# Packing the first weight chunk, the transposed activations and the norm gains into contiguous per-k-tile head loads, with buffers re-placed to suit

A Trainium2 kernel in raw Bass, reviewed for correctness before it was run.

## The reference

~~~python
import math
import jax, jax.numpy as jnp
from jax import lax
import numpy as np
D_MODEL = 1024
BATCH = 1
SEQ = 256
DEPTH = 1
HEAD_DIM = 64
MOBA_HEADS = 8
SB_HEADS = 8
MOBA_WIDTH = MOBA_HEADS * HEAD_DIM
SB_WIDTH = SB_HEADS * HEAD_DIM
MOBA_BLOCK = 256
MOBA_TOPK = 3
MOBA_Q_CHUNK = 16
SB_Q_BLOCK = 128
MEM_TOKENS = 256
X_HEADS = 4
X_HEAD_DIM = 128
X_WIDTH = X_HEADS * X_HEAD_DIM
D_FF = 4 * D_MODEL
IN_COLS = 3 * MOBA_WIDTH + 3 * SB_WIDTH + 2 * D_MODEL
RMS_EPS = 1e-6
NEG = -1e30
kernel_name = "hybrid_moba_stickbreak_gated_block"
def rmsnorm(x, g):
    x32 = x.astype(jnp.float32)
    y = x32 * lax.rsqrt(jnp.mean(x32 * x32, axis=-1, keepdims=True) + RMS_EPS)
    return (y * g.astype(jnp.float32)).astype(x.dtype)
def split_heads(t, n):
    B, S, _ = t.shape
    return t.reshape(B, S, n, -1).transpose(0, 2, 1, 3)
def merge_heads(t):
    B, H, S, dh = t.shape
    return t.transpose(0, 2, 1, 3).reshape(B, S, H * dh)
def alibi_slopes(n_heads):
    return jnp.asarray([2.0 ** (-8.0 * (h + 1) / n_heads) for h in range(n_heads)], dtype=jnp.float32)
def moba_attention(q, k, v):
    B, H, S, dh = q.shape
    scale = dh ** -0.5
    nb = -(-S // MOBA_BLOCK)
    pad = nb * MOBA_BLOCK - S
    kp = jnp.pad(k, ((0, 0), (0, 0), (0, pad), (0, 0)))
    vp = jnp.pad(v, ((0, 0), (0, 0), (0, pad), (0, 0)))
    kb = kp.reshape(B, H, nb, MOBA_BLOCK, dh)
    vb = vp.reshape(B, H, nb, MOBA_BLOCK, dh)
    k_mean = jnp.mean(kb.astype(jnp.float32), axis=3)
    slopes = alibi_slopes(H)
    topk = min(MOBA_TOPK, nb)
    nc = S // MOBA_Q_CHUNK
    q_chunks = q.reshape(B, H, nc, MOBA_Q_CHUNK, dh).transpose(2, 0, 1, 3, 4)
    bi = jnp.arange(B)[:, None, None, None]
    hi = jnp.arange(H)[None, :, None, None]
    blk_ar = jnp.arange(MOBA_BLOCK)
    def chunk(args):
        c, qx = args
        start = c * MOBA_Q_CHUNK
        t = (start + jnp.arange(MOBA_Q_CHUNK)).astype(jnp.int32)
        blk = start // MOBA_BLOCK
        qx32 = qx.astype(jnp.float32)
        gate = jnp.einsum('bhqd,bhnd->bhqn', qx32, k_mean)
        gate = jnp.where(jnp.arange(nb) < blk, gate, NEG)
        _, idx = lax.top_k(gate, topk)
        valid = idx < blk
        k_sel = kb[bi, hi, idx]
        v_sel = vb[bi, hi, idx]
        s_sel = jnp.einsum('bhqd,bhqnkd->bhqnk', qx, k_sel).astype(jnp.float32) * scale
        k_pos = idx[..., None] * MOBA_BLOCK + blk_ar
        dist = (t[None, None, :, None, None] - k_pos).astype(jnp.float32)
        s_sel = s_sel - slopes[None, :, None, None, None] * dist
        s_sel = jnp.where(valid[..., None], s_sel, NEG).reshape(B, H, MOBA_Q_CHUNK, topk * MOBA_BLOCK)
        k_own = lax.dynamic_slice_in_dim(kp, blk * MOBA_BLOCK, MOBA_BLOCK, axis=2)
        v_own = lax.dynamic_slice_in_dim(vp, blk * MOBA_BLOCK, MOBA_BLOCK, axis=2)
        own_pos = blk * MOBA_BLOCK + blk_ar
        d_own = (t[:, None] - own_pos[None, :]).astype(jnp.float32)
        s_own = jnp.einsum('bhqd,bhkd->bhqk', qx, k_own).astype(jnp.float32) * scale
        s_own = s_own - slopes[None, :, None, None] * d_own
        s_own = jnp.where(own_pos[None, :] <= t[:, None], s_own, NEG)
        p = jax.nn.softmax(jnp.concatenate([s_sel, s_own], axis=-1), axis=-1)
        p_sel = p[..., :topk * MOBA_BLOCK].reshape(B, H, MOBA_Q_CHUNK, topk, MOBA_BLOCK).astype(v.dtype)
        p_own = p[..., topk * MOBA_BLOCK:].astype(v.dtype)
        return (jnp.einsum('bhqnk,bhqnkd->bhqd', p_sel, v_sel)
                + jnp.einsum('bhqk,bhkd->bhqd', p_own, v_own))
    out = lax.map(chunk, (jnp.arange(nc, dtype=jnp.int32), q_chunks))
    return out.transpose(1, 2, 0, 3, 4).reshape(B, H, S, dh)
def stick_breaking_attention(q, k, v):
    B, H, S, dh = q.shape
    scale = dh ** -0.5
    outs = []
    for start in range(0, S, SB_Q_BLOCK):
        end = start + SB_Q_BLOCK
        qx = q[:, :, start:end]
        kx = k[:, :, :end]
        vx = v[:, :, :end]
        z = jnp.einsum('bhqd,bhkd->bhqk', qx, kx).astype(jnp.float32) * scale
        t = start + jnp.arange(SB_Q_BLOCK)
        s = jnp.arange(end)
        causal = s[None, :] < t[:, None]
        sp = jnp.where(causal, jax.nn.softplus(z), 0.0)
        log_rest = lax.cumsum(sp, axis=3, reverse=True) - sp
        a = jnp.where(causal, jnp.exp(jax.nn.log_sigmoid(z) - log_rest), 0.0)
        outs.append(jnp.einsum('bhqk,bhkd->bhqd', a.astype(v.dtype), vx))
    return jnp.concatenate(outs, axis=2)
def cross_attention(h, mem_n, w_q, w_kv, w_o):
    q = split_heads(h @ w_q, X_HEADS)
    kv = mem_n @ w_kv
    k = split_heads(kv[..., :X_WIDTH], X_HEADS)
    v = split_heads(kv[..., X_WIDTH:], X_HEADS)
    s = jnp.einsum('bhqd,bhkd->bhqk', q, k).astype(jnp.float32) * (X_HEAD_DIM ** -0.5)
    p = jax.nn.softmax(s, axis=-1).astype(v.dtype)
    return merge_heads(jnp.einsum('bhqk,bhkd->bhqd', p, v)) @ w_o
def setup_inputs(seed: int = 0) -> dict:
    key = jax.random.key(seed)
    ks = jax.random.split(key, 20)
    def w(k, shape, fan_in):
        return jax.random.normal(k, shape, jnp.float32) * (fan_in ** -0.5)
    def gain(k, shape):
        return 1.0 + 0.02 * jax.random.normal(k, shape, jnp.float32)
    L = DEPTH
    return {
        "x": jax.random.normal(ks[0], (BATCH, SEQ, D_MODEL), jnp.float32),
        "mem": jax.random.normal(ks[1], (BATCH, MEM_TOKENS, D_MODEL), jnp.float32),
        "g_mix": gain(ks[2], (L, D_MODEL)),
        "w_in": w(ks[3], (L, D_MODEL, IN_COLS), D_MODEL),
        "w_br_moba": w(ks[4], (L, MOBA_WIDTH, D_MODEL), MOBA_WIDTH),
        "w_br_sb": w(ks[5], (L, SB_WIDTH, D_MODEL), SB_WIDTH),
        "w_out": w(ks[6], (L, D_MODEL, D_MODEL), D_MODEL),
        "g_cross": gain(ks[7], (L, D_MODEL)),
        "g_mem": gain(ks[8], (L, D_MODEL)),
        "w_xq": w(ks[9], (L, D_MODEL, X_WIDTH), D_MODEL),
        "w_xkv": w(ks[10], (L, D_MODEL, 2 * X_WIDTH), D_MODEL),
        "w_xo": w(ks[11], (L, X_WIDTH, D_MODEL), X_WIDTH),
        "g_mlp": gain(ks[12], (L, D_MODEL)),
        "w_up": w(ks[13], (L, D_MODEL, D_FF), D_MODEL),
        "w_down": w(ks[14], (L, D_FF, D_MODEL), D_FF),
        "g_final": gain(ks[15], (D_MODEL,)),
    }
def reference(x, mem, g_mix, w_in, w_br_moba, w_br_sb, w_out, g_cross, g_mem,
              w_xq, w_xkv, w_xo, g_mlp, w_up, w_down, g_final):
    o1 = 3 * MOBA_WIDTH
    o2 = o1 + 3 * SB_WIDTH
    o3 = o2 + D_MODEL
    for l in range(DEPTH):
        h = rmsnorm(x, g_mix[l])
        proj = h @ w_in[l]
        qa = split_heads(proj[..., 0:MOBA_WIDTH], MOBA_HEADS)
        ka = split_heads(proj[..., MOBA_WIDTH:2 * MOBA_WIDTH], MOBA_HEADS)
        va = split_heads(proj[..., 2 * MOBA_WIDTH:o1], MOBA_HEADS)
        qb = split_heads(proj[..., o1:o1 + SB_WIDTH], SB_HEADS)
        kbh = split_heads(proj[..., o1 + SB_WIDTH:o1 + 2 * SB_WIDTH], SB_HEADS)
        vbh = split_heads(proj[..., o1 + 2 * SB_WIDTH:o2], SB_HEADS)
        gate_a = jax.nn.sigmoid(proj[..., o2:o3])
        gate_b = jax.nn.sigmoid(proj[..., o3:])
        y_a = merge_heads(moba_attention(qa, ka, va)) @ w_br_moba[l]
        y_b = merge_heads(stick_breaking_attention(qb, kbh, vbh)) @ w_br_sb[l]
        x = x + (gate_a * y_a + gate_b * y_b) @ w_out[l]
        x = x + cross_attention(rmsnorm(x, g_cross[l]), rmsnorm(mem, g_mem[l]),
                                w_xq[l], w_xkv[l], w_xo[l])
        u = rmsnorm(x, g_mlp[l]) @ w_up[l]
        x = x + jnp.square(jax.nn.relu(u)) @ w_down[l]
    return rmsnorm(x, g_final)
_drawn_inputs = setup_inputs
def setup_inputs(seed=0):
    import zlib
    import numpy as np
    out = dict(_drawn_inputs(seed))
    spreads = {}
    factors = {'g_mix': 5.273, 'g_cross': 8.0, 'g_mem': 8.0, 'g_mlp': 9.989, 'g_final': 8.056}
    for name, (base, spread) in spreads.items():
        noise = np.random.default_rng([zlib.crc32(name.encode()), seed]).standard_normal(out[name].shape)
        drawn = base * np.exp(spread * noise) if base else spread * noise
        out[name] = __import__('jax').numpy.asarray(drawn.astype(out[name].dtype))
    for name, factor in factors.items():
        out[name] = (out[name] * factor).astype(out[name].dtype)
    return out
~~~

## The kernel before

This version passed the check below.

Parts that the change does not touch are left out, as marked.

~~~python
import concourse.bass as bass
from concourse import mybir
from contextlib import ExitStack
P = 128
def weight_chunks(width, xw, d, ff):
    qkv, at = 3 * width, {}
    cols = [("w_in", 0, 8, base + 256 * j, 256) for base in (0, qkv) for j in range(4)]
    cols += [("w_in", 4 * j, 4, base, 512) for base in (2 * width, qkv + 2 * width) for j in range(2)]
    at["gate"] = len(cols)
    cols += [("w_in", 0, 8, 2 * qkv + 256 * j, 256) for j in range(2 * d // 256)]
    mem_k = [("w_xkv", 0, 8, 256 * j, 256) for j in range(2)]
    mem_v = [("w_xkv", 4 * j, 4, xw, 512) for j in range(2)]
    at["mem_k0"] = len(cols)
    cols += [mem_k[0]]
    at["branch"] = len(cols)
    cols += [(w, 0, 4, 512 * n, 512) for n in range(2) for w in ("w_br_moba", "w_br_sb")]
    at["out"] = len(cols)
    cols += [("w_out", 2 * j, 2, 0, 1024) for j in range(4)]
    at["mem_k1"], at["mem_v0"], at["xq"], at["mem_v1"] = (len(cols) + j for j in (0, 1, 2, 4))
    cols += [mem_k[1], mem_v[0]] + [("w_xq", 0, 8, 256 * j, 256) for j in range(2)] + [mem_v[1]]
    at["xo"] = len(cols)
    cols += [("w_xo", 2 * j, 2, 0, 1024) for j in range(2)]
    at["up"] = len(cols)
    pairs = ff // 256
    up = [("w_up", 0, 8, 256 * i, 256) for i in range(pairs)]
    down = [("w_down", 2 * i, 2, 0, d) for i in range(pairs)]
    cols += [up[0]]
    for i in range(1, pairs):
        cols += [up[i], down[i - 1]]
    cols += [down[-1]]
    return cols, at
def hybrid_layer(nc, x, xT, mem, memT, gains, g_final, weights, ff, out):
    fp32, f32r = mybir.dt.float32, mybir.dt.float32r
    ACT, ALU = mybir.ActivationFunctionType, mybir.AluOpType
    AX = mybir.AxisListType.X
    SEQ, D = x.shape[1], x.shape[2]
    TOK = SEQ // P
    KT = D // P
    HEADS, DH = 8, 64
    WIDTH = HEADS * DH
    XH, XDH = 4, 128
    XW = XH * XDH
    RING, RAW = 4, 6
    CH = 2048
    PAIRS = ff // (2 * P)
    EPS, NEG = 1e-6, -1e30
    assert (SEQ, TOK, KT) == (256, 2, 8)
    chunks, at_chunk = weight_chunks(WIDTH, XW, D, ff)
    GATE0, BR0, OUT0, XQ0, XO0, UP0 = (at_chunk[n] for n in ("gate", "branch", "out", "xq", "xo", "up"))
    MK = [at_chunk["mem_k0"], at_chunk["mem_k1"]]
    MV = [at_chunk["mem_v0"], at_chunk["mem_v1"]]
    LOOP0 = UP0 + 3
    LAST = len(chunks) - 1
    BODY = 12
    PEEL = (LAST - LOOP0) % BODY
    LOOP0 += PEEL
    ITERS = (LAST - LOOP0) // BODY
    assert (BODY % RING, BODY % RAW, PEEL % 4) == (0, 0, 0) and LAST == UP0 + 2 * PAIRS - 1
    X_PIECES = [(0, 1), (1, 2), (2, 4), (4, 6), (6, 8)]
    PIECES = [(0, *p) for p in X_PIECES] + [(1, k, k + 2) for k in range(0, 8, 2)] + [(2, 0, 4), (2, 4, 8)]
    def piece_no(i):
        return sum(k1 < KT for _, _, k1 in PIECES[:i + 1])
    ctx = ExitStack()
    with ctx:
        at = [(nc.sbuf_base + 31) // 32 * 32]
        def place(name, shape, dt=fp32, over=None):
            size = 4
            for s in shape[1:]:
                size *= s
            offset = at[0] if over is None else over
            t = nc.alloc_sbuf_tensor_at(name, shape, dt, offset=offset)
            if over is None:
                at[0] += (size + 31) // 32 * 32
            return t, offset
        def sb(name, shape, dt=fp32, over=None):
            return place(name, shape, dt, over)[0]
        def sem(name):
            return ctx.enter_context(nc.semaphore(name))
        raw, o = place("raw", [P, RAW, CH])
        w_lo = sb("w_lo", [P, RAW, CH], f32r, over=o)
        w_hi = sb("w_hi", [P, RING, CH], f32r)
        res = sb("res", [P, TOK, D])
        hT_hi = sb("hT_hi", [P, KT, SEQ], f32r)
        hT_lo = sb("hT_lo", [P, KT, SEQ], f32r)
        mT_hi = sb("mT_hi", [P, KT, SEQ], f32r)
        mT_lo = sb("mT_lo", [P, KT, SEQ], f32r)
        qkT, o = place("qkT", [P, 16, SEQ])
        zeros = sb("zeros", [P, P], over=o)
        xT_raw = sb("xT_raw", [P, KT, SEQ], over=o + 8192)
        mixT_hi = sb("mixT_hi", [P, KT, SEQ], f32r, over=o)
        mixT_lo = sb("mixT_lo", [P, KT, SEQ], f32r, over=o + 8192)
        xqT = sb("xqT", [P, XH, SEQ], over=o)
        v_tok, o = place("v_tok", [P, TOK, 2 * WIDTH])
        mkT = sb("mkT", [P, XH, SEQ], over=o)
        mv_tok = sb("mv_tok", [P, TOK, XW], over=o + 4096)
        gfin = sb("gfin", [P, D], over=o)
        gateT, o = place("gateT", [P, 16, SEQ])
        xs = sb("xs", [P, TOK, D], over=o)
        memT_raw = sb("memT_raw", [P, KT, SEQ], over=o)
        mem_tok = sb("mem_tok", [P, TOK, D], over=o + 8192)
        aT_hi = sb("aT_hi", [P, 8, SEQ], f32r)
        aT_lo = sb("aT_lo", [P, 8, SEQ], f32r)
        alibi, o = place("alibi", [P, HEADS, SEQ])
        mo_u = sb("mo_u", [P, 2, 384])
        mo_pT = sb("mo_pT", [P, 2, 384])
        sb_aT = sb("sb_aT", [P, 2, 384])
        sb_t, o_t = place("sb_t", [P, 2, 384])
        sp_hi = sb("sp_hi", [P, 2, 384], f32r, over=o_t)
        sb_sp, o_sp = place("sb_sp", [P, 2, 384])
        sp_lo = sb("sp_lo", [P, 2, 384], f32r, over=o_sp)
        gated_a = sb("gated_a", [P, 2, 512], over=o)
        gated_b = sb("gated_b", [P, 2, 512], over=o + 4096)
        x_p = sb("x_p", [P, XH, 512], over=o)
        x_pT = sb("x_pT", [P, XH, 512], over=o + 8192)
        relu = sb("relu", [P, 2, 512], over=o)
        relu2 = sb("relu2", [P, 2, 512], over=o + 4096)
        ident = sb("ident", [P, P])
        neg_ones_r = sb("neg_ones_r", [P, P], f32r)
        neg_ones = neg_ones_r[:, :].bitcast(fp32)
        ident_r = sb("ident_r", [P, P], f32r)
        neg_tri_r = sb("neg_tri_r", [P, P], f32r)
        future_r = sb("future_r", [P, 2, P], f32r)
        gT = sb("gT", [P, 32])
        rstd_diag = sb("rstd_diag", [P, SEQ])
        rstd_row = sb("rstd_row", [P, 2, SEQ])
        mem_row = sb("mem_row", [P, 2, SEQ])
        half = sb("half", [P, 2])
        stat = sb("stat", [P, 5, 2])
        var = sb("var", [P, 5, 2])
        rstd = sb("rstd", [P, 5, 2])
        mo_max = sb("mo_max", [P, 4])
        mo_nmax = sb("mo_nmax", [P, 4])
        mo_sum = sb("mo_sum", [P, 4])
        mo_rsum = sb("mo_rsum", [P, 4])
        x3_ms = sb("x3_ms", [P, TOK, 2])
        x_scale = sb("x_scale", [P, 2])
        x_max = sb("x_max", [P, XH, 2])
        x_bias = sb("x_bias", [P, XH, 2])
        x_sum = sb("x_sum", [P, XH, 2])
        x_rsum = sb("x_rsum", [P, XH, 2])
        assert at[0] <= nc.sbuf_usable_end
        X, MEM, X1, X2, X3 = range(5)
        G_MIX, G_CROSS, G_MEM, G_MLP = range(0, 32, 8)
        banks = ctx.enter_context(nc.psum_tensor("bank", [P, 8, 512], fp32))
        bank = [banks[:, i, :] for i in range(8)]
        MO_S, MO_PT, SB_Z, ATT_O = (2, 3), (6, 3), (4, 5), 7
        WARM_UP = 8
        V_BANKS, MV_BANKS, X_S, X_PT = ((0, 1), (6, 7)), (5, 2), (0, 1, 3, 6), (7, 4, 3, 6)
        X_ROW_BANK, MEM_ROW_BANK = 7, 1
        x_in = [sem(f"x_in{t}") for t in range(TOK)]
        xT_in = [sem(f"xT_in{q}") for q in range(len(X_PIECES))]
        piece_in = [sem(f"piece_in{i}") for i in range(len(PIECES))]
        piece_hi, piece_lo = sem("piece_hi"), sem("piece_lo")
        diag_ready, row_done, row_ready = sem("diag_ready"), sem("row_done"), sem("row_ready")
        gains_in, memT_in, mem_in, gfin_in = sem("gains_in"), sem("memT_in"), sem("mem_in"), sem("gfin_in")
        raw_in = [sem(f"raw_in{s}") for s in range(RAW)]
        stored = sem("stored")
        ident_ready, masks_ready, alibi_ready = sem("ident_ready"), sem("masks_ready"), sem("alibi_ready")
        zeros_ready = sem("zeros_ready")
        pool_step, dve_step = sem("pool_step"), sem("dve_step")
        w_hi_ready, w_lo_ready, w_used = sem("w_hi_ready"), sem("w_lo_ready"), sem("w_used")
        half_ready, sumsq_act, sumsq_dve = sem("half_ready"), sem("sumsq_act"), sem("sumsq_dve")
        rstd_ready = sem("rstd_ready")
        NAMES = {X: "x", MEM: "mem", X1: "x1", X2: "x2"}
        transposed = {n: sem(f"{NAMES[n]}_transposed") for n in (X1, X2)}
        hi_done = {n: sem(f"{s}_hi_done") for n, s in NAMES.items()}
        lo_done = {n: sem(f"{s}_lo_done") for n, s in NAMES.items()}
        qk_evac, v_evac, gate_evac = sem("qk_evac"), sem("v_evac"), sem("gate_evac")
        mo_s, mo_biased, mo_exp, mo_normed = sem("mo_s"), sem("mo_biased"), sem("mo_exp"), sem("mo_normed")
        mo_t, mo_pt = sem("mo_t"), sem("mo_pt")
        sb_z, sb_abs, sb_e, sb_ln = sem("sb_z"), sem("sb_abs"), sem("sb_e"), sem("sb_ln")
# ... lines 172 to 179 left out
        x_t, x_pt, x_av, xo_hi, xo_lo = sem("x_t"), sem("x_pt"), sem("x_av"), sem("xo_hi"), sem("xo_lo")
        u_relu, u_sq, u_hi, u_lo = sem("u_relu"), sem("u_sq"), sem("u_hi"), sem("u_lo")
        tile_done, x3_ready, gained = sem("tile_done"), sem("x3_ready"), sem("gained")
        fin, fin_act = sem("fin"), sem("fin_act")
        block = ctx.enter_context(nc.Block())
        @block.sync
        def _(sp):
            def load(c, slot, used=None):
                if used is not None:
                    sp.wait_ge(w_used, used)
                sp.dma_start(raw[:, slot, :], weights[bass.ds(c, 1), :, :].rearrange("c p n -> (c p) n"))\
                    .then_inc(raw_in[slot], 16)
            def load_piece(i):
                c, k0, k1 = PIECES[i]
                cols = slice(k0 * 256, k1 * 256)
                sp.dma_start(raw[:, c, cols], weights[c, :, cols]).then_inc(raw_in[c] if k1 == KT else piece_in[i], 16)
            for q, (k0, k1) in enumerate(X_PIECES):
                sp.dma_start(xT_raw[:, k0:k1, :], xT[:, k0:k1, :]).then_inc(xT_in[q], 16)
                load_piece(q)
            for i in range(len(X_PIECES), len(PIECES)):
                load_piece(i)
            load(3, 3)
            for t in range(TOK):
                sp.dma_start(res[:, t, :], x[0, t * P:(t + 1) * P, :]).then_inc(x_in[t], 16)
            for c in range(4, LOOP0):
                load(c, c % RAW, c - RAW + 1 if c >= RAW else None)
                if c == 8:
                    sp.dma_start(mem_tok[:, :, :], mem[0, :, :].rearrange("(t p) d -> p t d", p=P)).then_inc(mem_in, 16)
                if c == 9:
                    sp.wait_ge(sumsq_act, 1)
                    sp.wait_ge(sumsq_dve, 1)
                    sp.dma_start(memT_raw[:, :, :], memT[:, :, :]).then_inc(memT_in, 16)
            with sp.Fori(0, ITERS) as i:
                for c in range(LOOP0, LOOP0 + BODY):
                    load(BODY * i + c, c % RAW, BODY * i + (c - RAW + 1))
            load(LAST, LAST % RAW, LAST - RAW + 1)
            sp.wait_ge(x_av, XH)
            sp.dma_start(gfin[:, :], g_final.rearrange("(a d) -> a d", a=1).to_broadcast([P, D])).then_inc(gfin_in, 16)
            for t in range(TOK):
                sp.wait_ge(fin, t + 1)
                if t == TOK - 1:
                    sp.wait_ge(fin_act, 1)
                sp.dma_start(out[0, t * P:(t + 1) * P, :], xs[:, t, :]).then_inc(stored, 16)
            sp.wait_ge(stored, 16 * TOK)
        @block.gpsimd
        def _(pool):
# ... lines 226 to 267 left out
                nc.gpsimd.tensor_tensor(rstd[:, X3, t:t + 1], var[:, X3, t:t + 1], half[:, 0:1], ALU.pow)\
                    .then_inc(rstd_ready, 1)
        T_AT = {X1: [(b, m) for b in (0, 1, 6, 7) for m in range(2)],
                X2: [(0, 0), (1, 0), (7, 0), (4, 0), (2, 0), (2, 1), (3, 0), (3, 1)]}
        def t_tile(n, k):
            b, m = T_AT[n][k]
            return bank[b][:, SEQ * m:SEQ * m + SEQ]
        def bank_full(n, k):
            return 1 + max(j for j in range(KT) if T_AT[n][j][0] == T_AT[n][k][0])
        def flat(t):
            return t.rearrange("p b t -> p (b t)")
        @block.scalar
        def _(act):
            copy = nc.scalar.activation
            nc.scalar.preload_act_table_set("natural_log_exp_and_others")
            act.dma_start(gT[:, :], gains[:, :]).then_inc(gains_in, 16)
            def split_hi(slot, rslot, arrived, used):
                act.wait_ge(raw_in[rslot], arrived)
                if used is not None:
                    act.wait_ge(w_used, used)
                copy(w_hi[:, slot, :], raw[:, rslot, :], ACT.Copy).then_inc(w_hi_ready, 1)
            def split(c):
                split_hi(c % RING, c % RAW, 16 * (c // RAW + 1), c - RING + 1 if c >= RING else None)
            def high_T(n, k, dst, g):
                act.wait_ge(transposed[n], bank_full(n, k))
                copy(dst[:, k, :], t_tile(n, k), ACT.Copy, scale=gT[:, g + k:g + k + 1]).then_inc(hi_done[n], 1)
            def high_in(n, k, dst, whole, g):
                copy(dst[:, k, :], whole[:, k, :], ACT.Copy, scale=gT[:, g + k:g + k + 1])\
                    .then_inc(hi_done[n], 1)
            def split_piece(i):
                c, k0, k1 = PIECES[i]
                cols = slice(k0 * 256, k1 * 256)
                act.wait_ge(raw_in[c] if k1 == KT else piece_in[i], 16)
                copy(w_hi[:, c, cols], raw[:, c, cols], ACT.Copy)\
                    .then_inc(w_hi_ready if k1 == KT else piece_hi, 1)
            act.wait_ge(gains_in, 16)
            for q, (k0, k1) in enumerate(X_PIECES):
                act.wait_ge(xT_in[q], 16)
                for k in range(k0, k1):
                    high_in(X, k, hT_hi, xT_raw, G_MIX)
                split_piece(q)
            for i in range(len(X_PIECES), len(PIECES)):
                split_piece(i)
            split(3)
            act.wait_ge(x_in[0], 16)
            copy(xs[:, 0, :], res[:, 0, :], ACT.Square, accum_out=stat[:, X, 0:1]).then_inc(sumsq_act, 1)
            for c in range(4, 12):
                split(c)
            act.wait_ge(rstd_ready, 1)
            def v_out(b):
                act.wait_ge(w_used, 10 + 2 * b)
                for t in range(TOK):
                    copy(v_tok[:, t, b * WIDTH:(b + 1) * WIDTH], bank[V_BANKS[b][t]][:, :], ACT.Copy,
                         scale=rstd[:, X, t:t + 1]).then_inc(v_evac, 1)
            def att_high(p):
                act.wait_ge(sb_av, p + 1)
                copy(aT_hi[:, p:p + 5:4, :], bank[ATT_O].rearrange("p (b q) -> p b q", b=2), ACT.Copy)\
                    .then_inc(att_hi, 1)
            def softplus_exp(p):
                act.wait_ge(sb_z, p + 1)
                if p:
                    act.wait_ge(sb_c, p)
                copy(sb_t[:, :, :], banks[:, SB_Z[0]:SB_Z[1] + 1, 0:384], ACT.Abs).then_inc(sb_abs, 1)
                act.wait_ge(sb_abs, p + 1)
                copy(sb_t[:, :, :], sb_t[:, :, :], ACT.Exp, scale=-1.0).then_inc(sb_e, 1)
                act.wait_ge(sb_e, p + 1)
                copy(sb_t[:, :, :], sb_t[:, :, :], ACT.Ln, bias=1.0).then_inc(sb_ln, 1)
                act.wait_ge(mo_biased, p + 1)
                for i in range(2):
                    for q, (a, b) in enumerate(((0, 128), (128, 384))):
                        last = copy(mo_u[:, i, a:b], mo_u[:, i, a:b], ACT.Exp,
                                    bias=mo_nmax[:, 2 * i + q:2 * i + q + 1],
                                    accum_out=mo_sum[:, 2 * i + q:2 * i + q + 1])
                last.then_inc(mo_exp, 1)
                act.wait_ge(sb_raw, p + 1)
                copy(sp_hi[:, :, :], sb_sp[:, :, :], ACT.Copy).then_inc(sp_hi_done, 1)
            act.wait_ge(memT_in, 16)
            split(12)
            softplus_exp(0)
            v_out(0)
            split(13)
            for k in range(KT):
                high_in(MEM, k, mT_hi, memT_raw, G_MEM)
                if k == KT // 2:
                    split(14)
            v_out(1)
            split(15)
            for p in range(HEADS // 2):
                act.wait_ge(sb_c, p + 1)
                if p:
                    act.wait_ge(sb_av, p)
                copy(sb_aT[:, :, :], banks[:, SB_Z[0]:SB_Z[1] + 1, 0:384], ACT.Exp).then_inc(sb_exp, 1)
                split(GATE0 + 2 * p + 4)
                if p + 1 < HEADS // 2:
# ... lines 362 to 365 left out
            for n in range(2):
                for b in range(2):
                    s = gateT[:, 8 * b + 4 * n:8 * b + 4 * n + 4, :]
                    copy(s, s, ACT.Sigmoid).then_inc(sig_ready, 1)
                if n == 0:
                    split(24)
            for j in range(4):
                act.wait_ge(mixed, j + 1)
                copy(flat(mixT_hi[:, 2 * j:2 * j + 2, :]), gated_a[:, j % 2, :], ACT.Copy).then_inc(mix_hi, 1)
                if j == 1:
                    split(25)
# ... lines 377 to 383 left out
            for k in range(KT):
                high_T(X1, k, hT_hi, G_CROSS)
            split(32)
            split(33)
            for j in range(2):
                act.wait_ge(w_used, XQ0 + j + 1)
                copy(flat(xqT[:, 2 * j:2 * j + 2, :]), bank[(7, 4)[j]][:, :], ACT.Copy).then_inc(xq_evac, 1)
                if j == 0:
                    split(34)
            for h in range(XH):
                act.wait_ge(x_biased, h + 1)
                for t in range(TOK):
                    last = copy(x_p[:, h, SEQ * t:SEQ * t + SEQ], bank[X_S[h]][:, SEQ * t:SEQ * t + SEQ], ACT.Exp,
                                bias=x_bias[:, h, t:t + 1], scale=x_scale[:, t:t + 1],
                                accum_out=x_sum[:, h, t:t + 1])
# ... lines 399 to 401 left out
            for t in range(TOK):
                copy(mv_tok[:, t, :], bank[MV_BANKS[t]][:, :], ACT.Copy, scale=rstd[:, MEM, t:t + 1])\
                    .then_inc(mv_evac, 1)
            split(35)
            for p in range(2):
                act.wait_ge(x_av, 2 * p + 2)
                copy(flat(aT_hi[:, 2 * p:2 * p + 2, :]), bank[p][:, :], ACT.Copy).then_inc(xo_hi, 1)
            split(36)
            split(37)
            split(38)
            for k in range(KT):
                high_T(X2, k, hT_hi, G_MLP)
            split(39)
            def square_relu(b, used, relu_free, mine):
                act.wait_ge(w_used, used)
                if relu_free is not None:
                    act.wait_ge(u_sq, relu_free)
                copy(relu[:, b, :], bank[b][:, :], ACT.Relu).then_inc(u_relu, 1)
                act.wait_ge(u_relu, mine)
                copy(flat(aT_hi[:, 4 + 2 * b:6 + 2 * b, :]), relu[:, b, :], ACT.Square).then_inc(u_hi, 1)
            square_relu(0, UP0 + 1, None, 1)
            square_relu(1, UP0 + 2, None, 2)
            def mlp_steps(first, n, i=0):
                for c in range(first, first + n, 2):
                    for d in (c + 1, c + 2):
                        split_hi(d % RING, d % RAW, 16 * (BODY // RAW) * i + 16 * (d // RAW + 1),
                                 BODY * i + (d - RING + 1))
                    u = (c - UP0 + 1) // 2
# ... lines 430 to 433 left out
            for t in range(TOK):
                for c in range(2):
                    act.wait_ge(x3_ready, 2 * t + c + 1)
                    copy((relu, relu2)[t][:, c, :], res[:, t, 512 * c:512 * c + 512], ACT.Square, scale=D ** -0.5,
                         accum_out=x3_ms[:, t, c:c + 1]).then_inc(sumsq_act, 1)
            act.wait_ge(gained, 4)
            act.wait_ge(rstd_ready, 5)
            copy(xs[:, 1, D // 2:D], xs[:, 1, D // 2:D], ACT.Copy, scale=rstd[:, X3, 1:2]).then_inc(fin_act, 1)
        @block.vector
        def _(dve):
# ... lines 444 to 448 left out
            sub = ALU.subtract
            def low(dst, whole, high):
                return nc.vector.tensor_tensor(dst, whole, high.bitcast(fp32), sub)
            def split_lo(slot, rslot, hi):
                dve.wait_ge(w_hi_ready, hi)
                low(w_lo[:, rslot, :], raw[:, rslot, :], w_hi[:, slot, :]).then_inc(w_lo_ready, 1)
            def split(c):
                split_lo(c % RING, c % RAW, c + 1)
            def low_T(n, k, hi, lo, g):
                dve.wait_ge(hi_done[n], bank_full(n, k))
                nc.vector.scalar_tensor_tensor(lo[:, k, :], t_tile(n, k), gT[:, g + k:g + k + 1],
                                               hi[:, k, :].bitcast(fp32), ALU.mult, sub).then_inc(lo_done[n], 1)
            def sum_squares(scratch, src, n, t):
                return nc.vector.tensor_tensor_reduce(out=scratch, in0=src, in1=src, scale=1.0, scalar=0.0,
                                                      op0=ALU.mult, op1=ALU.add, accum_out=stat[:, n, t:t + 1])
            def low_in(n, k, hi, lo, whole, g):
                dve.wait_ge(hi_done[n], k + 1)
                nc.vector.scalar_tensor_tensor(lo[:, k, :], whole[:, k, :], gT[:, g + k:g + k + 1],
                                               hi[:, k, :].bitcast(fp32), ALU.mult, sub).then_inc(lo_done[n], 1)
            def split_piece(i):
                c, k0, k1 = PIECES[i]
                cols = slice(k0 * 256, k1 * 256)
                dve.wait_ge(*((w_hi_ready, c + 1) if k1 == KT else (piece_hi, piece_no(i))))
                low(w_lo[:, c, cols], raw[:, c, cols], w_hi[:, c, cols])\
                    .then_inc(w_lo_ready if k1 == KT else piece_lo, 1)
            def diagonal(n, rows):
                dve.wait_ge(rstd_ready, rows)
                for t in range(TOK):
                    last = nc.vector.tensor_scalar(rstd_diag[:, t * P:(t + 1) * P], ident[:, :], rstd[:, n, t:t + 1],
                                                   -1.0, ALU.mult, ALU.mult)
                last.then_inc(diag_ready, 1)
            def spread(dst, b, rows):
                dve.wait_ge(row_done, rows)
                for j in range(2):
                    last = nc.vector.tensor_copy(dst[:, j, :], bank[b][:, 0:SEQ])
                last.then_inc(row_ready, 1)
            nc.vector.memset(zeros[:, :], 0.0).then_inc(zeros_ready, 1)
            dve.wait_ge(gains_in, 16)
            for q, (k0, k1) in enumerate(X_PIECES):
                for k in range(k0, k1):
                    low_in(X, k, hT_hi, hT_lo, xT_raw, G_MIX)
                split_piece(q)
            for i in range(len(X_PIECES), len(PIECES)):
                split_piece(i)
            split(3)
            dve.wait_ge(x_in[1], 16)
            sum_squares(xs[:, 1, :], res[:, 1, :], X, 1).then_inc(sumsq_dve, 1)
            dve.wait_ge(ident_ready, 1)
            diagonal(X, 1)
            split(4)
            spread(rstd_row, X_ROW_BANK, 1)
            dve.wait_ge(row_ready, 1)
            for c in range(8):
                dve.wait_ge(w_used, c + 1)
                nc.vector.scalar_tensor_tensor(flat(qkT[:, 2 * c:2 * c + 2, :]), bank[c][:, :],
                                               DH ** -0.5 if c % 4 < 2 else 1.0, flat(rstd_row[:, :, :]),
                                               ALU.mult, ALU.mult).then_inc(qk_evac, 1)
                split(c + 5)
            dve.wait_ge(mem_in, 16)
            for t in range(TOK):
                last = sum_squares(mem_tok[:, t, :], mem_tok[:, t, :], MEM, t)
            last.then_inc(sumsq_dve, 1)
            def att_low(p):
                dve.wait_ge(att_hi, p + 1)
                low(aT_lo[:, p:p + 5:4, :], bank[ATT_O].rearrange("p (b q) -> p b q", b=2), aT_hi[:, p:p + 5:4, :])\
                    .then_inc(att_lo, 1)
            def scores(p):
# ... lines 516 to 518 left out
                for i in range(2):
                    for q, (a, b, c) in enumerate(((0, 128, 128), (128, 384, 0))):
                        last = nc.vector.tensor_tensor_reduce(out=mo_u[:, i, a:b], in0=bank[MO_S[i]][:, a:b],
                                                              in1=alibi[:, 2 * p + i, c:SEQ], scale=1.0, scalar=-3e38,
# ... lines 523 to 531 left out
                for i in range(2):
                    for q, (a, b) in enumerate(((0, 128), (128, 384))):
                        last = nc.vector.tensor_scalar(mo_u[:, i, a:b], mo_u[:, i, a:b],
                                                       mo_rsum[:, 2 * i + q:2 * i + q + 1], None, ALU.mult)
                last.then_inc(mo_normed, 1)
                dve.wait_ge(sp_hi_done, p + 1)
                low(sp_lo[:, :, :], sb_sp[:, :, :], sp_hi[:, :, :]).then_inc(sp_lo_done, 1)
            dve.wait_ge(alibi_ready, HEADS)
            scores(0)
            diagonal(MEM, 2)
            split(13)
            for k in range(KT):
                low_in(MEM, k, mT_hi, mT_lo, memT_raw, G_MEM)
                if k == KT // 2:
                    split(14)
# ... lines 547 to 574 left out
            for j in range(4):
# ... lines 576 to 588 left out
                dve.wait_ge(mix_hi, j + 1)
                low(flat(mixT_lo[:, 2 * j:2 * j + 2, :]), gated_a[:, jj, :], flat(mixT_hi[:, 2 * j:2 * j + 2, :]))\
                    .then_inc(mix_lo, 1)
                if j == 1:
# ... lines 593 to 596 left out
            def wait_tile(t, c, n, used):
                i = 2 * t + c
                dve.wait_ge(*((tile_done, 3 * n + i + 1) if i < 3 else (w_used, used)))
            def add_residual(n, used, banks, done):
                for t in range(TOK):
# ... lines 602 to 609 left out
            for k in range(KT):
                low_T(X1, k, hT_hi, hT_lo, G_CROSS)
            split(32)
            dve.wait_ge(x1_ready, TOK)
# ... lines 614 to 619 left out
            for h in range(XH):
                dve.wait_ge(x_s, h + 1)
                step(nc.vector.tensor_reduce(x_max[:, h, :], bank[X_S[h]][:, :].rearrange("p (t k) -> p t k", t=TOK),
                                             axis=AX, op=ALU.max))
                nc.vector.scalar_tensor_tensor(x_bias[:, h, :], x_max[:, h, :], -1.0, x_scale[:, :], ALU.mult,
                                               ALU.mult).then_inc(x_biased, 1)
# ... lines 626 to 681 left out
            def normed(t, cols):
                dve.wait_ge(gained, 2 * t + 2)
                dve.wait_ge(rstd_ready, 4 + t)
                nc.vector.tensor_scalar(xs[:, t, cols], xs[:, t, cols], rstd[:, X3, t:t + 1], None, ALU.mult)\
                    .then_inc(fin, 1)
            dve.wait_ge(gfin_in, 16)
            for t in range(TOK):
                for c in range(2):
# ... lines 690 to 695 left out
        def _(pe):
            mm, tr = nc.tensor.matmul, nc.tensor.transpose
            def weights_T(c, xh, xl, k0, nk, outs, used, kt_wait=None, between=None):
                cols = CH // nk
                if used is not None:
                    pe.wait_ge(w_lo_ready, used)
                order = [(k, m) for m in range(len(outs)) for k in range(nk)]
                if kt_wait:
# ... lines 704 to 715 left out
                last.then_inc(w_used, 1)
            def weights_move(chunk, xh, xl, k0, nk, outs, used, start, stop, tiles=False, between=None):
                cols = CH // nk
                wh, wl = w_hi[:, chunk % RING, :], w_lo[:, chunk % RAW, :]
                pe.wait_ge(w_lo_ready, used)
                for t in range(TOK):
                    for cs in ([[0], [1]] if tiles else [range(cols // 512)]):
# ... lines 723 to 733 left out
            def halves(b):
                return [bank[b][:, 0:SEQ], bank[b][:, SEQ:2 * SEQ]]
            def transpose_stream(n, src, ready):
                for t in range(TOK):
                    pe.wait_ge(ready, t + 1)
# ... lines 739 to 745 left out
            def pieces_of(c):
                def wait(k):
                    if c == 0:
                        pe.wait_ge(lo_done[X], k + 1)
                    for i, (chunk, k0, k1) in enumerate(PIECES):
                        if (chunk, k0) == (c, k):
                            pe.wait_ge(*((w_lo_ready, c + 1) if k1 == KT else (piece_lo, piece_no(i))))
                return wait
            def spread_rstd(b, n):
# ... lines 755 to 817 left out
            for p in range(HEADS // 2):
                if p == 0:
                    pe.wait_ge(v_evac, 2)
                    spread_rstd(MEM_ROW_BANK, 2)
                else:
                    pe.wait_ge(gate_evac, 2 * p - 1)
                pe.wait_ge(w_lo_ready, GATE0 + 2 * p + 1)
                gate(2 * p, 0)
                gate(2 * p, 1).then_inc(w_used, 1)
                pe.wait_ge(sp_lo_done, p + 1)
                for i in range(2):
                    z = bank[SB_Z[i]]
                    for sp in (sp_hi, sp_lo):
                        mm(z[:, 128:256], neg_ones_r[:, :], sp[:, i, 256:384], start=False, stop=False,
                           skip_group_check=True)
                    mm(z[:, 0:384], neg_tri_r[:, :], sp_hi[:, i, :], start=False, stop=False, skip_group_check=True)
# ... lines 834 to 842 left out
                t.then_inc(mo_t, 1)
                pe.wait_ge(*((gate_evac, 2 * p) if p else (row_ready, 2)))
                pe.wait_ge(w_lo_ready, GATE0 + 2 * p + 2)
                gate(2 * p + 1, 0)
                if p + 1 < HEADS // 2:
# ... lines 848 to 880 left out
            def cross_scores(p):
                pe.wait_ge(xq_evac, p + 1)
                for h in (2 * p, 2 * p + 1):
# ... lines 884 to 886 left out
                    last.then_inc(x_s, 1)
            weights_T(XQ0, hT_hi, hT_lo, 0, KT, halves(7), XQ0 + 1)
            weights_T(XQ0 + 1, hT_hi, hT_lo, 0, KT, halves(4), XQ0 + 2, None, lambda: cross_scores(0))
            weights_move(MV[1], mT_hi, mT_lo, 4, 4, mv_out, MV[1] + 1, False, True,
                         between=lambda: cross_scores(1))
# ... lines 892 to 911 left out
            def up(u, i=0, kt_wait=None):
                if u >= 2:
                    pe.wait_ge(u_relu, BODY // 2 * i + (u - 1))
                c = UP0 + max(2 * u - 1, 0)
                weights_T(c, hT_hi, hT_lo, 0, KT, halves(u % 2), BODY * i + (c + 1), kt_wait)
            def down(u, i=0, start=False, stop=False):
                pe.wait_ge(u_lo, BODY // 2 * i + (u + 1))
# ... lines 919 to 928 left out
                for u in range(first, first + BODY // 2):
                    up(u, i)
                    down(u - 1, i)
            down(PAIRS - 1, stop=True)
def kernel(**inputs):
    import numpy as np
    import concourse.bacc as bacc
    from concourse.bass_utils import run_bass_kernel_spmd
    def transposed(a):
        return a[0].T.reshape(-1, P, a.shape[1]).transpose(1, 0, 2)
    ff, width, xw = inputs["w_up"].shape[2], inputs["w_br_moba"].shape[1], inputs["w_xq"].shape[2]
    chunks, _ = weight_chunks(width, xw, inputs["x"].shape[2], ff)
    weights = np.stack([inputs[w][0, k0 * P:(k0 + nk) * P, c0:c0 + nc_].reshape(nk, P, nc_).transpose(1, 0, 2)
                        .reshape(P, nk * nc_) for w, k0, nk, c0, nc_ in chunks])
    gains = np.concatenate([inputs[g][0].reshape(-1, P).T for g in ("g_mix", "g_cross", "g_mem", "g_mlp")], axis=1)
    laid_out = {"x": inputs["x"], "xT": transposed(inputs["x"]), "mem": inputs["mem"],
                "memT": transposed(inputs["mem"]), "gains": gains, "g_final": inputs["g_final"], "weights": weights}
    nc = bacc.Bacc("TRN2", target_bir_lowering=False, num_devices=1)
    arrays, args = {}, []
    for name, a in laid_out.items():
        a = np.ascontiguousarray(a)
        arrays[f"in_{name}_dram"] = a
        args.append(nc.dram_tensor(f"in_{name}_dram", a.shape, mybir.dt.from_np(a.dtype), kind="ExternalInput").ap())
    shape = inputs["x"].shape
    out = nc.dram_tensor("out_dram", shape, mybir.dt.float32, kind="ExternalOutput").ap()
    hybrid_layer(nc, *args, ff, out)
    return run_bass_kernel_spmd(nc, [arrays], core_ids=[0]).results[0]["out_dram"]
~~~

## The change

The start of the kernel is bound by its first loads. The change packs the gains, the transposed x and weight chunk 0 on the host, so that each k-tile arrives with one contiguous DMA and the first also carries the gains. Chunks 1 and 2 get contiguous piece layouts too. ScalarE and VectorE then split x and weights k-tile by k-tile straight from the head buffer, and TensorE can start on chunk 0 as each tile lands.

~~~diff
--- before.py
+++ after.py
@@ -28,9 +28,9 @@
     for i in range(1, pairs):
         cols += [up[i], down[i - 1]]
     cols += [down[-1]]
     return cols, at
-def hybrid_layer(nc, x, xT, mem, memT, gains, g_final, weights, ff, out):
+def hybrid_layer(nc, x, head0, head, chunk1, chunk2, mem, memT, g_final, weights, ff, out):
     fp32, f32r = mybir.dt.float32, mybir.dt.float32r
     ACT, ALU = mybir.ActivationFunctionType, mybir.AluOpType
     AX = mybir.AxisListType.X
     SEQ, D = x.shape[1], x.shape[2]
@@ -55,10 +55,10 @@
     PEEL = (LAST - LOOP0) % BODY
     LOOP0 += PEEL
     ITERS = (LAST - LOOP0) // BODY
     assert (BODY % RING, BODY % RAW, PEEL % 4) == (0, 0, 0) and LAST == UP0 + 2 * PAIRS - 1
-    X_PIECES = [(0, 1), (1, 2), (2, 4), (4, 6), (6, 8)]
-    PIECES = [(0, *p) for p in X_PIECES] + [(1, k, k + 2) for k in range(0, 8, 2)] + [(2, 0, 4), (2, 4, 8)]
+    GAINS = 32
+    PIECES = [(0, k, k + 1) for k in range(KT)] + [(1, k, k + 2) for k in range(0, 8, 2)] + [(2, 0, 4), (2, 4, 8)]
     def piece_no(i):
         return sum(k1 < KT for _, _, k1 in PIECES[:i + 1])
     ctx = ExitStack()
     with ctx:
@@ -83,15 +83,19 @@
         hT_hi = sb("hT_hi", [P, KT, SEQ], f32r)
         hT_lo = sb("hT_lo", [P, KT, SEQ], f32r)
         mT_hi = sb("mT_hi", [P, KT, SEQ], f32r)
         mT_lo = sb("mT_lo", [P, KT, SEQ], f32r)
+        gT, o_gains = place("gT", [P, GAINS])
         qkT, o = place("qkT", [P, 16, SEQ])
-        zeros = sb("zeros", [P, P], over=o)
-        xT_raw = sb("xT_raw", [P, KT, SEQ], over=o + 8192)
+        assert o == o_gains + 4 * GAINS
+        head_in0 = sb("head_in0", [P, GAINS + 2 * SEQ], over=o_gains)
+        head_raw = sb("head_raw", [P, KT, 2 * SEQ], over=o)
+        xT_raw, w0_raw = head_raw[:, :, 0:SEQ], head_raw[:, :, SEQ:2 * SEQ]
         mixT_hi = sb("mixT_hi", [P, KT, SEQ], f32r, over=o)
         mixT_lo = sb("mixT_lo", [P, KT, SEQ], f32r, over=o + 8192)
         xqT = sb("xqT", [P, XH, SEQ], over=o)
         v_tok, o = place("v_tok", [P, TOK, 2 * WIDTH])
+        zeros = sb("zeros", [P, P], over=o)
         mkT = sb("mkT", [P, XH, SEQ], over=o)
         mv_tok = sb("mv_tok", [P, TOK, XW], over=o + 4096)
         gfin = sb("gfin", [P, D], over=o)
         gateT, o = place("gateT", [P, 16, SEQ])
@@ -119,9 +123,8 @@
         neg_ones = neg_ones_r[:, :].bitcast(fp32)
         ident_r = sb("ident_r", [P, P], f32r)
         neg_tri_r = sb("neg_tri_r", [P, P], f32r)
         future_r = sb("future_r", [P, 2, P], f32r)
-        gT = sb("gT", [P, 32])
         rstd_diag = sb("rstd_diag", [P, SEQ])
         rstd_row = sb("rstd_row", [P, 2, SEQ])
         mem_row = sb("mem_row", [P, 2, SEQ])
         half = sb("half", [P, 2])
@@ -147,14 +150,14 @@
         WARM_UP = 8
         V_BANKS, MV_BANKS, X_S, X_PT = ((0, 1), (6, 7)), (5, 2), (0, 1, 3, 6), (7, 4, 3, 6)
         X_ROW_BANK, MEM_ROW_BANK = 7, 1
         x_in = [sem(f"x_in{t}") for t in range(TOK)]
-        xT_in = [sem(f"xT_in{q}") for q in range(len(X_PIECES))]
+        raw_in = [sem(f"raw_in{s}") for s in range(RAW)]
+        head_arrived = [sem(f"head_arrived{k}") for k in range(KT - 1)] + [raw_in[0]]
         piece_in = [sem(f"piece_in{i}") for i in range(len(PIECES))]
         piece_hi, piece_lo = sem("piece_hi"), sem("piece_lo")
         diag_ready, row_done, row_ready = sem("diag_ready"), sem("row_done"), sem("row_ready")
-        gains_in, memT_in, mem_in, gfin_in = sem("gains_in"), sem("memT_in"), sem("mem_in"), sem("gfin_in")
-        raw_in = [sem(f"raw_in{s}") for s in range(RAW)]
+        memT_in, mem_in, gfin_in = sem("memT_in"), sem("mem_in"), sem("gfin_in")
         stored = sem("stored")
         ident_ready, masks_ready, alibi_ready = sem("ident_ready"), sem("masks_ready"), sem("alibi_ready")
         zeros_ready = sem("zeros_ready")
         pool_step, dve_step = sem("pool_step"), sem("dve_step")
@@ -191,13 +194,14 @@
                     .then_inc(raw_in[slot], 16)
             def load_piece(i):
                 c, k0, k1 = PIECES[i]
                 cols = slice(k0 * 256, k1 * 256)
-                sp.dma_start(raw[:, c, cols], weights[c, :, cols]).then_inc(raw_in[c] if k1 == KT else piece_in[i], 16)
-            for q, (k0, k1) in enumerate(X_PIECES):
-                sp.dma_start(xT_raw[:, k0:k1, :], xT[:, k0:k1, :]).then_inc(xT_in[q], 16)
-                load_piece(q)
-            for i in range(len(X_PIECES), len(PIECES)):
+                src = (chunk1, chunk2)[c - 1][k0 // (k1 - k0)]
+                sp.dma_start(raw[:, c, cols], src).then_inc(raw_in[c] if k1 == KT else piece_in[i], 16)
+            sp.dma_start(head_in0[:, :], head0).then_inc(head_arrived[0], 16)
+            for k in range(1, KT):
+                sp.dma_start(head_raw[:, k, :], head[k - 1]).then_inc(head_arrived[k], 16)
+            for i in range(KT, len(PIECES)):
                 load_piece(i)
             load(3, 3)
             for t in range(TOK):
                 sp.dma_start(res[:, t, :], x[0, t * P:(t + 1) * P, :]).then_inc(x_in[t], 16)
@@ -279,9 +283,8 @@
         @block.scalar
         def _(act):
             copy = nc.scalar.activation
             nc.scalar.preload_act_table_set("natural_log_exp_and_others")
-            act.dma_start(gT[:, :], gains[:, :]).then_inc(gains_in, 16)
             def split_hi(slot, rslot, arrived, used):
                 act.wait_ge(raw_in[rslot], arrived)
                 if used is not None:
                     act.wait_ge(w_used, used)
@@ -299,15 +302,14 @@
                 cols = slice(k0 * 256, k1 * 256)
                 act.wait_ge(raw_in[c] if k1 == KT else piece_in[i], 16)
                 copy(w_hi[:, c, cols], raw[:, c, cols], ACT.Copy)\
                     .then_inc(w_hi_ready if k1 == KT else piece_hi, 1)
-            act.wait_ge(gains_in, 16)
-            for q, (k0, k1) in enumerate(X_PIECES):
-                act.wait_ge(xT_in[q], 16)
-                for k in range(k0, k1):
-                    high_in(X, k, hT_hi, xT_raw, G_MIX)
-                split_piece(q)
-            for i in range(len(X_PIECES), len(PIECES)):
+            for k in range(KT):
+                act.wait_ge(head_arrived[k], 16)
+                high_in(X, k, hT_hi, xT_raw, G_MIX)
+                copy(w_hi[:, 0, k * SEQ:k * SEQ + SEQ], w0_raw[:, k, :], ACT.Copy)\
+                    .then_inc(w_hi_ready if k == KT - 1 else piece_hi, 1)
+            for i in range(KT, len(PIECES)):
                 split_piece(i)
             split(3)
             act.wait_ge(x_in[0], 16)
             copy(xs[:, 0, :], res[:, 0, :], ACT.Square, accum_out=stat[:, X, 0:1]).then_inc(sumsq_act, 1)
@@ -482,14 +484,15 @@
                 for j in range(2):
                     last = nc.vector.tensor_copy(dst[:, j, :], bank[b][:, 0:SEQ])
                 last.then_inc(row_ready, 1)
             nc.vector.memset(zeros[:, :], 0.0).then_inc(zeros_ready, 1)
-            dve.wait_ge(gains_in, 16)
-            for q, (k0, k1) in enumerate(X_PIECES):
-                for k in range(k0, k1):
-                    low_in(X, k, hT_hi, hT_lo, xT_raw, G_MIX)
-                split_piece(q)
-            for i in range(len(X_PIECES), len(PIECES)):
+            for k in range(KT):
+                dve.wait_ge(head_arrived[k], 16)
+                low_in(X, k, hT_hi, hT_lo, xT_raw, G_MIX)
+                dve.wait_ge(*((w_hi_ready, 1) if k == KT - 1 else (piece_hi, k + 1)))
+                low(w_lo[:, 0, k * SEQ:k * SEQ + SEQ], w0_raw[:, k, :], w_hi[:, 0, k * SEQ:k * SEQ + SEQ])\
+                    .then_inc(w_lo_ready if k == KT - 1 else piece_lo, 1)
+            for i in range(KT, len(PIECES)):
                 split_piece(i)
             split(3)
             dve.wait_ge(x_in[1], 16)
             sum_squares(xs[:, 1, :], res[:, 1, :], X, 1).then_inc(sumsq_dve, 1)
@@ -940,10 +943,13 @@
     chunks, _ = weight_chunks(width, xw, inputs["x"].shape[2], ff)
     weights = np.stack([inputs[w][0, k0 * P:(k0 + nk) * P, c0:c0 + nc_].reshape(nk, P, nc_).transpose(1, 0, 2)
                         .reshape(P, nk * nc_) for w, k0, nk, c0, nc_ in chunks])
     gains = np.concatenate([inputs[g][0].reshape(-1, P).T for g in ("g_mix", "g_cross", "g_mem", "g_mlp")], axis=1)
-    laid_out = {"x": inputs["x"], "xT": transposed(inputs["x"]), "mem": inputs["mem"],
-                "memT": transposed(inputs["mem"]), "gains": gains, "g_final": inputs["g_final"], "weights": weights}
+    head = np.concatenate([transposed(inputs["x"]), weights[0].reshape(P, 8, -1)], axis=2).transpose(1, 0, 2)
+    laid_out = {"x": inputs["x"], "head0": np.concatenate([gains, head[0]], axis=1), "head": head[1:],
+                "chunk1": weights[1].reshape(P, 4, -1).transpose(1, 0, 2),
+                "chunk2": weights[2].reshape(P, 2, -1).transpose(1, 0, 2), "mem": inputs["mem"],
+                "memT": transposed(inputs["mem"]), "g_final": inputs["g_final"], "weights": weights}
     nc = bacc.Bacc("TRN2", target_bir_lowering=False, num_devices=1)
     arrays, args = {}, []
     for name, a in laid_out.items():
         a = np.ascontiguousarray(a)
~~~

## The check

The check is the build for the chip, then a run in the instruction-level simulator with its race detector on. The run must end, and the outputs must be finite and agree with the reference within bounds. The ways it can end:

A. it passes
B. a data race: two accesses to the same memory (SBUF, PSUM or DRAM) that nothing orders, a PSUM bank conflict among them
C. a semaphore race: a wait that different increments can meet, or an increment or clear that is not ordered with a wait and can change what the wait sees
D. deadlock or hang: instructions wait on each other for ever, whether the build finds the cycle, the simulator stops, or the run times out
E. NaN or inf turns up in an output or on the way
F. wrong values: finite, but they differ from the reference by more than the check allows
G. a read of memory that was never written or still holds another tile's data, or an access out of bounds
H. the build refuses the kernel: no space, an operand or instruction that the hardware rules do not allow, or a check of the builder such as low-precision accumulation
I. the chip stops the program with an error

## The review, before the run

**Placement.** `gT` takes 4·32 = 128 bytes, already a multiple of 32, so `assert o == o_gains + 4 * GAINS` holds. `head_raw` is 8·512·4 = 16384 bytes, exactly the size of `qkT`. `head_in0` covers 128 + 2048 bytes, which is `gT` plus `head_raw[:, 0, :]`. `o` is still the `qkT` offset for `mixT_hi`, `mixT_lo` and `xqT`. Total space is unchanged, because `gT` only moved.

**Host layout.** `head` is (P, 8, 512) transposed to (8, P, 512). `head0` is (P, 544) and `head[1:]` is (7, P, 512), indexed by `head[k - 1]`. Chunks 0 to 2 are all 8×256. `chunk1` as (4, P, 512) and `chunk2` as (2, P, 1024) therefore match `k0 // (k1 - k0)` and the destination `cols`. The order of `laid_out` matches the new signature.

**head_raw against qkT.** This is the riskiest reuse, since the head now covers all of `qkT` and not only its upper half. VectorE writes `qkT[:, 2c:2c+2]` after `dve.wait_ge(w_used, c + 1)`.
- `w_used` 1 needs TensorE past `lo_done[X]` 8 and `w_lo_ready` 1, so VectorE's reads of the head are complete.
- ScalarE's reads are closed by VectorE's own waits on `hi_done[X]` k+1, on `piece_hi` k+1 and on `w_hi_ready` 1.

**gT.** VectorE and ScalarE each wait `head_arrived[0]` for 16 before the first read. One DMA feeds that semaphore, so 16 means everything has landed, as the Trainium skill's "DMA: Bandwidth & Descriptors" states.

**raw slot 0 and raw_in[0].** Chunk 0 no longer passes through `raw`, but `w_lo[:, 0]` still aliases slot 0. Chunk 6 loads there after `w_used` ≥ 1, which follows TensorE's last read of `w_lo[:, 0]`. `head_arrived[7]` is `raw_in[0]`, so the k = 7 load brings it to 16. Chunk 6 brings it to 32, and `split(6)` waits for 16·(6//6+1) = 32. The new VectorE wait for 16 on it precedes `w_used` 1, so chunk 6's increment cannot satisfy it.

**Piece counts.** `piece_no` is 1 to 7 for chunk 0 (k = 7 also gives 7), then 8, 9, 10, 10 for chunk 1 and 11, 11 for chunk 2. ScalarE adds 7 to `piece_hi` in the head loop, then 3 and 1. VectorE does the same for `piece_lo`. `w_hi_ready` and `w_lo_ready` step once at k = 7, at piece 11 and at piece 13, which matches `c + 1`. `pieces_of(0)` now waits on every k, ending with `w_lo_ready` 1. No wait lacks its increment.

**zeros.** It moved to the start of `v_tok`. VectorE writes it and the visible code signals `zeros_ready`. The earlier version destroyed it after `w_used` 1, so every reader must finish early. The first write over it is now `v_out(0)`, behind `act.wait_ge(w_used, 10)` and, through `softplus_exp(0)`, behind `mo_biased`. That is later than before. Nothing visible writes `v_tok` sooner.

**Cycles.** ScalarE waits only on DMAs in the head loop, VectorE on DMAs and ScalarE, and TensorE on VectorE. There is no loop among them.

**Numerics.** The split is the same copy and subtraction on the same values. `SEQ` equals the 256-column stride of chunk 0, so `k*SEQ` addresses `w_hi` and `w_lo` correctly.

**Uninitialised reads.** `gT` and `head_raw[:, 0]` are filled through the alias `head_in0`. By bytes all of it is written: 32 gain columns and 512 head columns.

**Least trust.** Builder acceptance comes first: the partial indexing `head[k - 1]`, tensors whose only writer is an alias, and four more semaphores net (7 + 14 against 5 + 11 + 1). Roughly 120 semaphores by count, partly estimated, stay under the 256 on the core, of which some are reserved. A leftover use of `gains_in`, `xT_in` or `X_PIECES` in lines not shown would also stop the build, though every visible use is replaced.

Chances: A 90%, B 3%, C 1%, D 1%, E 0.5%, F 1%, G 1%, H 2%, I 0.5%.

Forecast: A

## The result

The version read memory that it had not written, or went out of bounds.

~~~text
RuntimeError: Attempt to read data for sbuf tensor head_raw_60 (id: 17) accessed memory that's potentially conflicting with
  - head_in0_59 (line 71, 
~~~

## The repair

A later version passed the same check. Against the failing version:

~~~diff
--- before.py
+++ after.py
@@ -78,23 +78,24 @@
             return ctx.enter_context(nc.semaphore(name))
         raw, o = place("raw", [P, RAW, CH])
         w_lo = sb("w_lo", [P, RAW, CH], f32r, over=o)
         w_hi = sb("w_hi", [P, RING, CH], f32r)
         res = sb("res", [P, TOK, D])
         hT_hi = sb("hT_hi", [P, KT, SEQ], f32r)
         hT_lo = sb("hT_lo", [P, KT, SEQ], f32r)
         mT_hi = sb("mT_hi", [P, KT, SEQ], f32r)
         mT_lo = sb("mT_lo", [P, KT, SEQ], f32r)
-        gT, o_gains = place("gT", [P, GAINS])
+        gains_room, o_gains = place("gains_room", [P, GAINS])
         qkT, o = place("qkT", [P, 16, SEQ])
         assert o == o_gains + 4 * GAINS
-        head_in0 = sb("head_in0", [P, GAINS + 2 * SEQ], over=o_gains)
-        head_raw = sb("head_raw", [P, KT, 2 * SEQ], over=o)
+        head_all = sb("head_all", [P, GAINS + KT * 2 * SEQ], over=o_gains)
+        gT = head_all[:, 0:GAINS]
+        head_raw = head_all[:, GAINS:GAINS + KT * 2 * SEQ].rearrange("p (k n) -> p k n", k=KT)
         xT_raw, w0_raw = head_raw[:, :, 0:SEQ], head_raw[:, :, SEQ:2 * SEQ]
         mixT_hi = sb("mixT_hi", [P, KT, SEQ], f32r, over=o)
         mixT_lo = sb("mixT_lo", [P, KT, SEQ], f32r, over=o + 8192)
         xqT = sb("xqT", [P, XH, SEQ], over=o)
         v_tok, o = place("v_tok", [P, TOK, 2 * WIDTH])
         zeros = sb("zeros", [P, P], over=o)
         mkT = sb("mkT", [P, XH, SEQ], over=o)
         mv_tok = sb("mv_tok", [P, TOK, XW], over=o + 4096)
         gfin = sb("gfin", [P, D], over=o)
@@ -191,19 +192,19 @@
                 if used is not None:
                     sp.wait_ge(w_used, used)
                 sp.dma_start(raw[:, slot, :], weights[bass.ds(c, 1), :, :].rearrange("c p n -> (c p) n"))\
                     .then_inc(raw_in[slot], 16)
             def load_piece(i):
                 c, k0, k1 = PIECES[i]
                 cols = slice(k0 * 256, k1 * 256)
                 src = (chunk1, chunk2)[c - 1][k0 // (k1 - k0)]
                 sp.dma_start(raw[:, c, cols], src).then_inc(raw_in[c] if k1 == KT else piece_in[i], 16)
-            sp.dma_start(head_in0[:, :], head0).then_inc(head_arrived[0], 16)
+            sp.dma_start(head_all[:, 0:GAINS + 2 * SEQ], head0).then_inc(head_arrived[0], 16)
             for k in range(1, KT):
                 sp.dma_start(head_raw[:, k, :], head[k - 1]).then_inc(head_arrived[k], 16)
             for i in range(KT, len(PIECES)):
                 load_piece(i)
             load(3, 3)
             for t in range(TOK):
                 sp.dma_start(res[:, t, :], x[0, t * P:(t + 1) * P, :]).then_inc(x_in[t], 16)
             for c in range(4, LOOP0):
                 load(c, c % RAW, c - RAW + 1 if c >= RAW else None)
~~~

## Why

**Fault.** The k = 0 part of the head is written under one tensor name and read under another. Three lines place three SBUF tensors, one of which overlaps the other two:

- `gT, o_gains = place("gT", [P, GAINS])`
- `head_in0 = sb("head_in0", [P, GAINS + 2 * SEQ], over=o_gains)`
- `head_raw = sb("head_raw", [P, KT, 2 * SEQ], over=o)`

Per partition, counted from `o_gains`, `gT` is bytes 0 to 127 and `head_in0` is bytes 0 to 2175. `head_raw` starts at byte 128. `head_in0` therefore covers all of `gT` and all 2048 bytes of `head_raw[:, 0, :]`.

**Order of events.** SyncE issues `sp.dma_start(head_in0[:, :], head0)`, which writes these bytes as `head_in0`. The other seven head loads write `head_raw[:, k, :]` under the name `head_raw`.

ScalarE passes `act.wait_ge(head_arrived[k], 16)` for k = 0. It then runs `high_in(X, k, hT_hi, xT_raw, G_MIX)`, whose input is `xT_raw[:, 0, :]`, that is `head_raw[:, 0, 0:SEQ]`.

This is the first read of `head_raw` in the program. VectorE's `low_in` for k = 0 waits `hi_done[X]` for 1, which that ScalarE copy increments.

The bytes hold the right data, and the read is ordered after the load. The simulator still refuses it, because they were last written as `head_in0`. That fits the message, which reports a read "for sbuf tensor head_raw_60" on memory "potentially conflicting with" `head_in0_59`.

The message's "line 71" is the `nc.alloc_sbuf_tensor_at` call in `place`, by the line numbers in the diff. Every tensor placed this way shares that line, so it does not locate the read.

**Repair.** One tensor now owns the whole head: `head_all = sb("head_all", [P, GAINS + KT * 2 * SEQ], over=o_gains)`. `gT` and `head_raw` became views of it, the latter through `rearrange("p (k n) -> p k n", k=KT)`. The first load writes `head_all[:, 0:GAINS + 2 * SEQ]`. Writer and readers now use one tensor, so nothing conflicts.

`gains_room` only reserves the 128 bytes that `gT` used to reserve. Addresses, data and semaphores do not change. The repair therefore gives the bytes one owner, and no value or ordering needed correcting. Every changed line belongs to it.

The passing run adds one thing. `qkT` and `mixT_hi` are later written over most of `head_all`, yet `gT` is still read from it in `high_T`. The check therefore goes by the bytes accessed and not by whole tensors.

Other overlays whose writes and reads are both visible, such as `w_lo` over `raw`, are loaded or computed under the same name they are read by. They passed before the change and pass after the repair.

**Not settled.** The printed message breaks off, so the instruction is inferred from program order. The same `high_in` reads `gT` as its scale, also written only through `head_in0`. Why the message names `head_raw` and not `gT` is not shown. A fix that merged only `head_in0` and `head_raw` and left `gT` separate is not run. By the same reasoning it should be refused at the `gT` read.

## On a chip

Nothing shown suggests harm on a chip, though the failing version was not run on one. The Trainium skill's "SBUF — State Buffer" page describes an operand as a start address with steps and counts, so the name a tensor had in the builder is not part of it. The code makes both readers wait for the load's full 16, which the skill's DMA page equates with all data landed, so only the checker objects.

## The review in hindsight

The review saw the exact place and closed it wrongly: "`gT` and `head_raw[:, 0]` are filled through the alias `head_in0`. By bytes all of it is written". It assumed that written bytes are enough for a read. The simulator also tracks which tensor the bytes belong to, and here refuses a read of bytes that still belong to another one.

Under least trust it listed "tensors whose only writer is an alias", but treated this as a question of builder acceptance. It gave H 2% and G 1%, where G was the letter.

The code gave the warning before any run. In the earlier version these buffers are filled under the name they are read by: `gT` by `act.dma_start(gT[:, :], gains[:, :])`, `xT_raw` by a load into `xT_raw`, `w_lo` by `low(w_lo...)`. The change was the first to write `head_in0`, which no visible line reads, and then read `gT` and `head_raw[:, 0]`, which nothing visible writes. The checks of layout, counts and reuse found no other fault, and the later version passed without changing those parts.

## What to carry to other kernels

When one load is made to fill two buffers through an overlaid tensor, list for each range of bytes the tensor that wrote it last and the tensor that reads it. In this simulator the two must be the same tensor for reads such as these by ScalarE and VectorE, even when address, data and ordering are all right. Allocate one tensor over the whole range and take the parts as slices or rearranged views of it along the free dimension. Keep overlaid tensors for reuse in time, where each name writes its bytes before it reads them, and check separately that each such write is ordered after the last access under the earlier name.
